# A change to a kernel

A Trainium2 kernel in raw Bass. Each change is traced through the code before it is run; then its result is given, and at the end why.

## The inputs

From the reference program:

~~~python
D_MODEL = 2048
BATCH = 1
SEQ = 256
DEPTH = 1
DEC_BATCH = 8
DEC_SEQ = 4
PAST_LEN = 2048
PAGE_SIZE = 128
D_MIX = D_MODEL
D_CONV = D_MIX // 2
D_POOL = D_MIX - D_CONV
CONV_HEADS = 8
CONV_WIDTH = 31
POOL_WINDOWS = (2, 4, 8, 16)
N_POOL_GROUPS = len(POOL_WINDOWS)
POOL_GROUP_DIM = D_POOL // N_POOL_GROUPS
POOL_MAX_W = max(POOL_WINDOWS)
N_EXPERT_GROUPS = 4
EXPERTS_PER_GROUP = 8
N_EXPERTS = N_EXPERT_GROUPS * EXPERTS_PER_GROUP
TOP_K_IN_GROUP = 2
D_EXPERT = 512
PROJ_COLS = 2 * D_CONV + D_POOL
EPS = 1e-6
kernel_name = "hymba_conv_pool_hiermoe_step"
_drawn_inputs = setup_inputs
def setup_inputs(seed: int = 0) -> dict:
    key = jax.random.key(seed)
    ks = jax.random.split(key, 24)
    f = jnp.float32
    nrm = lambda k, shape, s: jax.random.normal(k, shape, f) * s
    return {
        "x_prompt": nrm(ks[0], (BATCH, SEQ, D_MODEL), 1.0),
        "x_sample": nrm(ks[1], (DEC_BATCH, DEC_SEQ, D_MODEL), 1.0),
        "state_conv": nrm(ks[2], (DEPTH, DEC_BATCH, CONV_WIDTH - 1, D_CONV), 0.5),
        "state_pool": nrm(ks[3], (DEPTH, DEC_BATCH, POOL_MAX_W - 1, D_POOL), 1.0),
        "g_mix": 1.0 + nrm(ks[4], (DEPTH, D_MODEL), 0.02),
        "w_in": nrm(ks[5], (DEPTH, D_MODEL, PROJ_COLS), D_MODEL ** -0.5),
        "w_dw": nrm(ks[6], (DEPTH, CONV_WIDTH, D_CONV), CONV_WIDTH ** -0.5),
        "b_dw": nrm(ks[7], (DEPTH, D_CONV), 0.02),
        "ln_g": 1.0 + nrm(ks[8], (DEPTH, D_CONV), 0.02),
        "ln_b": nrm(ks[9], (DEPTH, D_CONV), 0.02),
        "w_pool": nrm(ks[10], (DEPTH, N_POOL_GROUPS, POOL_GROUP_DIM, POOL_GROUP_DIM), POOL_GROUP_DIM ** -0.5),
        "pool_scale": 1.0 + nrm(ks[11], (DEPTH, D_POOL), 0.1),
        "w_out": nrm(ks[12], (DEPTH, D_MIX, D_MODEL), 0.5 * D_MIX ** -0.5),
        "g_ffn": 1.0 + nrm(ks[13], (DEPTH, D_MODEL), 0.02),
        "w_rg": nrm(ks[14], (DEPTH, D_MODEL, N_EXPERT_GROUPS), D_MODEL ** -0.5),
        "b_rg": nrm(ks[15], (DEPTH, N_EXPERT_GROUPS), 0.01),
        "w_re": nrm(ks[16], (DEPTH, D_MODEL, N_EXPERTS), D_MODEL ** -0.5),
        "b_re": nrm(ks[17], (DEPTH, N_EXPERTS), 0.01),
        "w_gate": nrm(ks[18], (DEPTH, N_EXPERTS, D_MODEL, D_EXPERT), D_MODEL ** -0.5),
        "w_up": nrm(ks[19], (DEPTH, N_EXPERTS, D_MODEL, D_EXPERT), D_MODEL ** -0.5),
        "w_down": nrm(ks[20], (DEPTH, N_EXPERTS, D_EXPERT, D_MODEL), D_EXPERT ** -0.5),
        "g_final": 1.0 + nrm(ks[21], (D_MODEL,), 0.02),
    }
def setup_inputs(seed=0):
    import zlib
    import numpy as np
    out = dict(_drawn_inputs(seed))
    spreads = {}
    factors = {'ln_g': 3.552, 'b_rg': 68.228, 'g_final': 21.127, 'ln_b': 10.268, 'b_re': 6.452}
    for name, (base, spread) in spreads.items():
        noise = np.random.default_rng([zlib.crc32(name.encode()), seed]).standard_normal(out[name].shape)
        drawn = base * np.exp(spread * noise) if base else spread * noise
        out[name] = __import__('jax').numpy.asarray(drawn.astype(out[name].dtype))
    for name, factor in factors.items():
        out[name] = (out[name] * factor).astype(out[name].dtype)
    return out
~~~

## The kernel

This version passes the check below. Parts that the changes do not touch are left out, as marked.

~~~python
import concourse.bass as bass
from concourse import mybir
from contextlib import ExitStack
F32 = mybir.dt.float32
I32 = mybir.dt.int32
ALU = mybir.AluOpType
ACT = mybir.ActivationFunctionType
AXX = mybir.AxisListType.X
P = 128
D = 2048
KT = D // P
SEQ, NSEQ, SLEN = 256, 8, 4
NS = NSEQ * SLEN
NTOK = SEQ + NS
TS = (128, 128, 32)
T0 = (0, 128, 256)
TT = len(TS)
LANDING = (2, 0, 1)
assert sum(TS) == NTOK and T0[2] == SEQ and TS[2] == NS
QC = D // 4
CT = 8
DC = CT * P
W, HC = 31, 30
PERC = 2 * W + 4
HP = 15
AEXT = HC + NTOK
ULINE = HP + SEQ + NSEQ * (HP + SLEN)
SM0 = HP + SEQ
NE, NG, EG = 32, 4, 8
FE = 512
NR = NG + NE
EPS = 1e-6
BIG = 1e30
BLK = 64
CAP = 64
OVP = (2 * NTOK // CAP + 1) // 2
PAIRS = NE // 2
# ... lines 38 to 44 stand in the diff
SELB = (0, 1, 7, 0)
PARTB = ((0, 1, 6, 7), (4, 5, 2, 3))
GU_WORDS = KT * 2 * FE
WD_WORDS = (FE // P) * D
O_HT = 0
O_UL = O_HT + KT * NTOK
O_HIST = O_UL + CT * ULINE
O_ST = O_HIST + CT * NSEQ * HC
O_PROW = O_ST + CT * NTOK
O_AW = O_PROW + DC
O_HW = O_AW + 2 * AEXT
O_ACC = O_HW + 2 * NSEQ * (HC + SLEN)
O_VW = O_ACC + 2 * NTOK
O_SG = O_VW + 2 * NTOK
assert O_SG + 2 * NTOK <= GU_WORDS and CT * NTOK <= GU_WORDS - O_AW
O_MIX = GU_WORDS
# ... lines 61 to 63 left out
O_YC = O_MIX + KT * NTOK
# ... lines 65 to 71 left out
WSLOT = KT * 2 * P
class Chain:
    def __init__(self, engine, sem):
        self.engine, self.sem, self.base, self.n = engine, sem, 0, 0
# ... lines 76 to 78 left out
    def link(self, ins):
        self.step(ins)
        self.engine.wait_ge(self.sem, self.base + self.n)
    def loop(self, i, per):
        self.start, self.per = self.base + self.n, per
        self.base, self.n = self.start + i * per, 0
    def end(self, times):
        assert self.n == self.per, (self.n, self.per)
        self.base, self.n = self.start + times * self.per, 0
def hybrid_decoder_step(nc, x_prompt, x_sample, state_conv, state_pool, g_mix, w_in, w_dw, b_dw, ln_g, ln_b,
# ... lines 89 to 91 left out
    with ctx:
        def sb(name, shape, dt=F32):
            return ctx.enter_context(nc.sbuf_tensor(name, shape, dt))
        def sem(name):
            return ctx.enter_context(nc.semaphore(name))
        yexp_dram = nc.dram_tensor("expert_rows", [NTOK * 4, D // 2], F32).ap()
        arena = sb("arena", [P, GU_WORDS + WD_WORDS])
        stage = sb("stage", [P, 2 * WSLOT])
        x1r = sb("x1r", [P, TT, D])
        xT = sb("xT", [P, KT * NTOK])
        ysb = sb("ysb", [P, 2, 2 * FE])
        x1w = sb("x1w", [P, 4 * NTOK])
        wr = sb("wr", [P, KT * NR])
        ident = sb("ident", [P, P])
        ones = sb("ones", [P, P])
        earlier = sb("earlier", [P, P])
        pv = sb("pv", [64, P])
        pvT = sb("pvT", [P, 64])
# ... lines 110 to 113 left out
        lns = sb("lns", [P, 4 * NTOK])
# ... lines 115 to 119 left out
        silu_table = sb("silu_table", [P, 1])
# ... lines 121 to 124 left out
        both = sb("both", [P, NR])
        preload = sb("preload", [P, 1])
# ... lines 127 to 132 left out
        bias = sb("bias", [P, NR])
# ... lines 134 to 164 left out
        cut = sb("cut", [P, 2 * 2 * TT, 1])
# ... lines 166 to 173 left out
        ps = [ctx.enter_context(nc.psum_tensor(f"bank{b}", [P, 512], F32)) for b in range(8)]
        def words(t, off, n, parts=P):
            return t[0:parts, off:off + n]
        def dyn(t, off, n, parts=P):
# ... lines 178 to 183 stand in the diff
        prow = words(arena, O_PROW, DC, 120)
        prod = words(arena, O_ST, 2 * NS * W).rearrange("p (c t w) -> p c t w", c=2, t=NS)
        sT = words(arena, O_ST, CT * NTOK).rearrange("p (j t) -> p j t", j=CT)
        aw = words(arena, O_AW, 2 * AEXT).rearrange("p (c t) -> p c t", c=2)
        hw = words(arena, O_HW, 2 * NSEQ * (HC + SLEN)).rearrange("p (c s t) -> p c s t", c=2, s=NSEQ)
        acc = words(arena, O_ACC, 2 * NTOK).rearrange("p (c t) -> p c t", c=2)
        vw = words(arena, O_VW, 2 * NTOK).rearrange("p (c t) -> p c t", c=2)
        sg = words(arena, O_SG, 2 * NTOK).rearrange("p (c t) -> p c t", c=2)
        sqw = words(arena, O_AW, CT * NTOK).rearrange("p (j t) -> p j t", j=CT)
        mixT = words(arena, O_MIX, KT * NTOK).rearrange("p (k t) -> p k t", k=KT)
        ws = words(arena, O_WS, 4 * ULINE).rearrange("p (a j t) -> p a j t", a=2, j=2)
        yc = words(arena, O_YC, CT * NTOK).rearrange("p (j t) -> p j t", j=CT)
        ak = words(arena, O_AK, CT * AK).rearrange("p (j t) -> p j t", j=CT)
        uk = words(arena, O_UK, CT * UK).rearrange("p (j t) -> p j t", j=CT)
        strow = words(arena, O_HT, 2 * DC, AK).rearrange("p (a c) -> p a c", a=2)
        wgu = words(arena, 0, GU_WORDS).rearrange("p (c g k f) -> p c g k f", c=2, g=2, k=8)
# ... lines 200 to 202 left out
        wsl = [words(stage, a * WSLOT, WSLOT).rearrange("p (k c) -> p k c", k=KT) for a in range(2)]
        xgT = words(stage, 0, D).rearrange("p (k s) -> p k s", k=KT)
        xTk = xT[:, :].rearrange("p (k t) -> p k t", k=KT)
# ... lines 206 to 214 left out
        diag = words(x1w, 0, TT * P).rearrange("p (t c) -> p t c", t=TT)
# ... lines 216 to 227 left out
        pgm, pgf, pbd, plg, plb, pps = (pvT[:, a:b] for a, b in ((0, 16), (16, 32), (32, 40), (40, 48), (48, 56), (56, 64)))
        x_in = [sem(f"x_in{t}") for t in range(TT)]
        pv_in = sem("pv_in")
# ... lines 231 to 237 left out
        slot_in = [sem(f"slot_in{a}") for a in range(2)]
# ... lines 239 to 248 left out
        work_ready = sem("work_ready")
# ... lines 250 to 260 left out
        rest_zero = sem("rest_zero")
# ... lines 262 to 266 left out
        pvT_mm = sem("pvT_mm")
        xT_mm = sem("xT_mm")
        rbc_mm = sem("rbc_mm")
        wdT_mm = sem("wdT_mm")
        hist_mm = sem("hist_mm")
        vg_mm = sem("vg_mm")
        u_mm = sem("u_mm")
        sum_mm = sem("sum_mm")
        sumsq_mm = sem("sumsq_mm")
        st_mm = sem("st_mm")
        wp_mm = sem("wp_mm")
        o_mm = sem("o_mm")
# ... lines 279 to 281 left out
        both_ready = sem("both_ready")
# ... lines 283 to 289 left out
        pvT_ready = sem("pvT_ready")
        xT_ready = sem("xT_ready")
        wdT_ready = sem("wdT_ready")
        hist_ready = sem("hist_ready")
        v_evac = sem("v_evac")
# ... lines 295 to 299 left out
        sq_ready = sem("sq_ready")
        st_ready = sem("st_ready")
        wp_ready = sem("wp_ready")
        mix_ready = sem("mix_ready")
# ... lines 304 to 310 left out
        y0_ready = sem("y0_ready")
        act_chain = sem("act_chain")
        dve_chain = sem("dve_chain")
# ... lines 314 to 319 stand in the diff
        sum_ready = sem("sum_ready")
        half_sq = sem("half_sq")
        var_ready = sem("var_ready")
        yn_ready = sem("yn_ready")
# ... lines 324 to 356 left out
        def _(sp):
            sp.dma_start(x1r[0:NS, 2, :], xs_rows).then_inc(x_in[2], 16)
            for t in range(2):
                sp.dma_start(x1r[:, t, :], x_prompt[0, T0[t]:T0[t] + P, :]).then_inc(x_in[t], 16)
            sp.dma_start(wsl[0][:, 0:KT // 2, :], win[:, 0:KT // 2, 0:COL]).then_inc(half_in, 16)
            sp.dma_start(wsl[0][:, KT // 2:KT, :], win[:, KT // 2:KT, 0:COL]).then_inc(slot_in[0], 16)
            sp.dma_start(wsl[1], win[:, :, DC:DC + COL]).then_inc(slot_in[1], 16)
            with sp.Fori(1, 4) as g:
                for a in range(2):
                    sp.wait_ge(vg_mm, 4 * g + 2 * a - 2)
                    sp.dma_start(wsl[a], win[:, :, bass.DynSlice(g * COL + a * DC, COL)]).then_inc(slot_in[a], 16)
            for c in range(4):
                sp.wait_ge(vg_mm if c < 2 else u_mm, 14 + 2 * c if c < 2 else 2 * c - 2)
                sp.dma_start(wsl[c % 2], win[:, :, 2 * DC + (3 - c) * COL:2 * DC + (4 - c) * COL]).then_inc(slot_in[c % 2], 16)
            sp.wait_ge(u_mm, 6)
            sp.dma_start(wsl[0][:, 0:CT, :], wpool).then_inc(slot_in[0], 16)
# ... lines 373 to 380 left out
            def load_wd_part(e, s, h, j):
                w = wdown[:, bass.DynSlice(e, 1), h, j, :].rearrange("p o d -> p (o d)")
                sp.dma_start(wdn[s][h][:, j * D:(j + 1) * D], w).then_inc(wd_in[s][h], 16)
# ... lines 384 to 386 left out
            for c in range(8):
                if c == 0:
                    sp.wait_ge(u_mm, CT)
                elif c == 1:
                    sp.wait_ge(wp_mm, CT)
                else:
                    sp.wait_ge(o_mm, 2 * c - 2)
                sp.dma_start(wsl[(c + 1) % 2], wout[:, :, c * COL:(c + 1) * COL]).then_inc(slot_in[(c + 1) % 2], 16)
# ... lines 395 to 399 left out
                if c == 6:
                    sp.wait_ge(mix_ready, CT)
                    load_wd_part(0, 0, 1, 1)
            sp.wait_ge(o_mm, KT - 2)
            load_wd_part(1, 1, 1, 0)
            load_wd_part(1, 1, 1, 1)
            sp.wait_ge(o_mm, KT)
# ... lines 407 to 455 left out
            for t in range(2):
                for c in range(2):
                    sp.dma_start(yg[:, t, c, :], by_token[T0[t]:T0[t] + P, c * D:(c + 1) * D]).then_inc(yg_in[t][c], 16)
            sp.wait_ge(gu_used, 4 * NE)
            for c in range(2):
                sp.dma_start(yq[:, c, :], by_token[SEQ:NTOK, c * D:(c + 1) * D].rearrange("t (q d) -> q t d", q=4)).then_inc(yq_in[c], 16)
            sp.wait_ge(yq_in[1], 16)
            sp.dma_start(gfin, g_final[None, :].to_broadcast([P, D])).then_inc(gfin_in, 16)
            sp.dma_start(gfq, g_final.rearrange("(q o d) -> q o d", q=4, o=1).to_broadcast([4, NS, QC])).then_inc(gfin_in, 16)
            sp.wait_ge(out_ready, 1)
            sp.dma_start(y_prompt[0, 0:P, :], yg[:, 0, 0, :]).then_inc(fin_out, 16)
            for c in range(2):
                sp.wait_ge(out_ready, 2 + c)
                sp.dma_start(y_prompt[0, P:SEQ, c * (D // 2):(c + 1) * (D // 2)],
                             yg[:, 1, 0, c * (D // 2):(c + 1) * (D // 2)]).then_inc(fin_out, 16)
# ... lines 471 to 474 left out
        def _(pe):
            def stay_awake(n, bank=1):
                for _ in range(n):
                    pe.matmul(ps[bank][:, 0:P], ones[:, :], ones[:, :], start=True, stop=True)
# ... lines 479 to 484 stand in the diff
                    if i:
                        pe.wait_ge(xT_ready, 4 * (i - 1) + b + 1)
# ... lines 487 to 505 stand in the diff
                    for j in (2 * b, 2 * b + 1):
                        for a in range(2):
                            o = (j % 2) * 240 + a * 120
                            last = pe.transpose(ps[HISTB[b]][:, o:o + 120], crow[:, a, j * P:(j + 1) * P], ident[0:120, 0:120])
                    last.then_inc(hist_mm, 1)
                for b in range(2):
                    pe.wait_ge(hist_ready, b + 1)
                    for j in range(4 * b, 4 * b + 4):
                        o = (j % 4) * 120
                        last = pe.transpose(ps[HISTB[4 + b]][:, o:o + 120], prow[:, j * P:(j + 1) * P], ident[0:120, 0:120])
                    last.then_inc(hist_mm, 1)
            def dense(bank, a, cc, rhs, order=range(KT), late=None, each=None, between=None):
                for n, k in enumerate(order):
                    if each:
                        pe.wait_ge(each, k + 1)
                    if late and n == KT // 2:
                        pe.wait_ge(*late)
                    if between and n == KT // 2:
                        between()
                    last = pe.matmul(ps[bank][:, 0:NTOK], wsl[a][:, k, cc * P:(cc + 1) * P], rhs[:, k, :],
                                     start=(n == 0), stop=(n == KT - 1))
# ... lines 527 to 537 stand in the diff
                    pe.wait_ge(slot_in[a], 16 * g + 16)
                    if a:
                        pe.wait_ge(v_evac, 2 * g + 1)
                    for cc in range(2):
                        dense(2 * a + cc, a, cc, hT).then_inc(vg_mm, 1)
                pe.wait_ge(v_evac, 2 * g + 2)
            def channel_sum(bank, parts):
                for j in range(2):
                    last = pe.matmul(ps[bank][:, 0:NTOK], ones[:, :], parts[:, j, :], start=(j == 0), stop=(j == 1))
                return last
            def pool_inputs(m):
                c, r = m % 2, m // 2
                pe.wait_ge(slot_in[c], 16 * (5 + r))
                if r == 0:
                    pe.wait_ge(v_evac if c == 0 else g_evac, CT)
                else:
                    pe.wait_ge(u_evac[c], 2)
                for cc in range(2):
                    dense(2 * c + cc, c, cc, hT).then_inc(u_mm, 1)
            pool_inputs(0)
            pool_inputs(1)
            pool_inputs(2)
            pe.wait_ge(sum_ready, 1)
            channel_sum(4, sqw[:, 4:6, :]).then_inc(sum_mm, 1)
            pool_inputs(3)
            pe.wait_ge(sq_ready, 1)
            channel_sum(5, sqw[:, 0:2, :]).then_inc(sumsq_mm, 1)
            pe.wait_ge(keep_ready, CT // 2)
            pe.wait_ge(hist_ready, 6)
            for b in range(2):
                for j in range(4 * b, 4 * b + 4):
                    last = pe.transpose(ps[6 + b][0:AK, (j % 4) * P:(j % 4 + 1) * P], ak[:, j, :], ident[:, :])
                last.then_inc(st_mm, 1)
            pe.wait_ge(u_evac[0], 4)
            pe.wait_ge(u_evac[1], 4)
            for b in range(2):
                for j in range(4 * b, 4 * b + 4):
                    last = pe.transpose(ps[2 + b][0:UK, (j % 4) * P:(j % 4 + 1) * P], uk[:, j, :], ident[:, :])
                last.then_inc(st_mm, 1)
            pe.wait_ge(slot_in[0], 16 * 7)
            pe.wait_ge(nmean_ready, 1)
            pe.wait_ge(var_ready, 1)
            for i in range(CT):
                g, dd = NG - 1 - i // 2, i % 2
                pe.wait_ge(s_ready, 2 * (i // 2) + 2)
                if i >= 2:
                    pe.wait_ge(wp_ready, i - 1)
                for a in range(2):
                    last = pe.matmul(ps[4 + i % 2][:, 0:NTOK], wsl[0][:, 2 * g + a, dd * P:(dd + 1) * P], sT[:, 2 * g + a, :],
                                     start=(a == 0), stop=(a == 1))
                last.then_inc(wp_mm, 1)
            pe.wait_ge(wp_ready, CT)
            pooled_first = tuple(range(CT, KT)) + tuple(range(CT))
            def router(n):
                for j in range(2):
                    pe.wait_ge(x1_ready[j], n + 1)
                    last = pe.matmul(ps[5][BLK * j:BLK * j + NR, 0:NTOK], wr3[:, 2 * n + j, :], xTk[:, 2 * n + j, :],
                                     start=False, stop=(n == KT // 2 - 1))
                return last
            def square_sums(parts):
                for part in parts:
                    for t in range(TT):
                        pe.matmul(ps[7][0:TS[t], t:t + 1], part[:, T0[t]:T0[t] + TS[t]], ones[:, 0:1], start=False, stop=False)
            def first_squares():
                pe.matmul(ps[7][:, 0:TT], zero[:, :], ones[:, 0:TT], start=True, stop=False)
# ... lines 603 to 605 left out
            def token_rows(i):
# ... lines 607 to 609 left out
                for q in range(4):
                    last = pe.transpose(ps[ROWB[i % len(ROWB)]][0:TS[t], q * P:(q + 1) * P],
                                        xTk[:, 4 * o + q, T0[t]:T0[t] + TS[t]], ident[:, :])
                last.then_inc(row_mm, 1)
            for n in range(KT):
                a = 1 - n % 4 // 2
                if n % 2 == 0:
                    pe.wait_ge(slot_in[a], 16 * (n // 4) + (16 * 7 if a else 16 * 8))
                if n >= 2:
                    pe.wait_ge(x1_ready[n % 2], n // 2)
                if n == 0:
                    dense(0, a, 0, mixT, order=pooled_first, late=(mix_ready, CT)).then_inc(o_mm, 1)
                    pe.wait_ge(st_ready, 4)
                    pe.wait_ge(wrs_ready, 1)
                    pe.matmul(ps[5][:, 0:NTOK], zero[:, :], mixT[:, 0, :], start=True, stop=False)
                else:
                    dense(n % 2, a, n % 2, mixT, between=first_squares if n == KT - 1 else None).then_inc(o_mm, 1)
                if n >= 2 and n % 2 == 0:
                    router(n // 2 - 1)
            token_rows(0)
            router(KT // 2 - 1).then_inc(router_mm, 1)
            pe.wait_ge(x1_squared, KT // 2 + 1)
            square_sums((sq_pair[1][:, 1, :],))
            pe.matmul(ps[7][:, 0:TT], zero[:, :], ones[:, 0:TT], start=False, stop=True).then_inc(norm_mm, 1)
            token_rows(1)
            token_rows(2)
            pe.wait_ge(both_ready, 1)
            pe.wait_ge(logT_ready, 1)
            for t in range(TT):
                last = pe.matmul(ps[6][0:TS[t], t * NR:(t + 1) * NR], logT[:, T0[t]:T0[t] + TS[t]], both[0:BLK + NR, :], start=True, stop=True)
# ... lines 640 to 657 left out
            pe.wait_ge(rest_zero, 2)
# ... lines 659 to 745 left out
            for t in range(2):
# ... lines 747 to 750 left out
                for m in range(2):
# ... lines 752 to 755 left out
                    for h in range(2):
                        pe.matmul(ps[PARTB[t][2 * m + h]][:, :], lastT[BLK * h:BLK * (h + 1), T0[t]:T0[t] + P],
                                  ylast[BLK * h:BLK * (h + 1), 512 * m:512 * (m + 1)], start=(t == 0), stop=True).then_inc(part_mm, 1)
# ... lines 759 to 769 left out
        def _(act):
            vecs = ((g_mix, 0, 16), (g_ffn, 16, 32), (b_dw, 32, 40), (ln_g, 40, 48), (ln_b, 48, 56), (pool_scale, 56, 64))
            for v, a, b in vecs:
                act.dma_start(pv[a:b, :], v[0].rearrange("(j p) -> j p", p=P)).then_inc(pv_in, 16)
# ... lines 774 to 787 stand in the diff
                    act.copy(vw[:, cc, :], ps[cc][:, 0:NTOK]).then_inc(v_evac, 1)
            def gates(g):
                for cc in range(2):
# ... lines 791 to 797 stand in the diff
            act.copy(wdT3[:, :, W:32].rearrange("p j o -> p (j o)"), pbd).then_inc(wdT_ready, 1)
            for b in range(4):
                act.wait_ge(hist_mm, b + 1)
                act.copy(words(arena, O_HIST + 480 * b, 480), ps[HISTB[b]][:, 0:480]).then_inc(hist_ready, 1)
            for b in range(2):
                act.wait_ge(hist_mm, 5 + b)
                for j in range(4):
                    dst = uline[:, 4 * b + j, SM0:ULINE].rearrange("p (s t) -> p s t", s=NSEQ)[:, :, 0:HP]
                    last = act.copy(dst, ps[HISTB[4 + b]][:, 120 * j:120 * (j + 1)].rearrange("p (s t) -> p s t", s=NSEQ))
                last.then_inc(hist_ready, 1)
            gates(0)
            with act.Fori(1, 4) as g:
                values(g)
                gates(g)
            def pool_line(n):
                c, j = n % 4, CT - 2 - 2 * (n // 2) + n % 2
                act.wait_ge(u_mm, n + 1)
                act.copy(uline[:, j, HP:SM0], ps[c][:, 0:SEQ])
                act.copy(uk[:, j, :], ps[c][:, SEQ - HP:NTOK])
                act.copy(uline[:, j, SM0:ULINE].rearrange("p (s t) -> p s t", s=NSEQ)[:, :, HP:HP + SLEN],
                         ps[c][:, SEQ:NTOK].rearrange("p (s t) -> p s t", s=NSEQ)).then_inc(u_evac[c // 2], 1)
            for n in range(6):
                pool_line(n)
            act.wait_ge(sum_mm, 1)
            act.activation(nmean[:, :], ps[4][:, 0:NTOK], ACT.Copy, scale=-1.0 / DC).then_inc(nmean_ready, 1)
            act.wait_ge(centred, 1)
            act.activation(words(arena, O_AW, CT * NTOK), words(arena, O_YC, CT * NTOK), ACT.Square).then_inc(squared, 1)
            pool_line(6)
            pool_line(7)
            act.wait_ge(var_ready, 1)
            act.activation(lnr[:, :], lnv[:, :], ACT.Sqrt).then_inc(sqrt_done, 1)
            for i in range(CT):
                act.wait_ge(wp_mm, i + 1)
                j = CT - 2 - 2 * (i // 2) + i % 2
                act.activation(mixT[:, CT + j, :], ps[4 + i % 2][:, 0:NTOK], ACT.Copy, scale=pps[:, j:j + 1]).then_inc(wp_ready, 1)
            act.activation(silu_table[:, :], ones[:, 0:1], ACT.Silu)
            act.wait_ge(yn_ready, 1)
            for j in range(CT):
                act.activation(mixT[:, j, :], yc[:, j, :], ACT.Silu, bias=plb[:, j:j + 1], scale=plg[:, j:j + 1]).then_inc(mix_ready, 1)
            for n, (b, r) in enumerate(((6, AK), (7, AK), (2, UK), (3, UK))):
                act.wait_ge(st_mm, n + 1)
                act.copy(strow[0:r, n // 2, (n % 2) * 512:(n % 2 + 1) * 512], ps[b][0:r, :]).then_inc(st_ready, 1)
            act.wait_ge(st_ready, 4)
            act.dma_start(conv_p[0, 0], strow[0:HC, 0, :]).then_inc(st_out, 16)
            act.dma_start(conv_s[0, :, HC - SLEN:HC, :], strow[HC:AK, 0, :]).then_inc(st_out, 16)
            act.dma_start(pool_p[0, 0], strow[0:HP, 1, :]).then_inc(st_out, 16)
            act.dma_start(pool_s[0, :, HP - SLEN:HP, :], strow[HP:UK, 1, :]).then_inc(st_out, 16)
            act.activation(preload[:, :], ones[:, 0:1], ACT.Sqrt)
            def token_square(n, j0, j1):
# ... lines 847 to 850 left out
                act.activation(sq_pair[n % 2][:, j0:j1, :], xTk[:, 2 * n + j0:2 * n + j1, :], ACT.Square).then_inc(x1_squared, 1)
            def token_rows(i):
                o, t = i // TT, i % TT
                act.wait_ge(row_mm, i + 1)
                act.copy(x1p[0:TS[t], t, 32 * o:32 * o + 32, :],
                         ps[ROWB[i % len(ROWB)]][0:TS[t], :].rearrange("r (p k) -> r p k", k=KT)).then_inc(row_evac, 1)
# ... lines 857 to 862 left out
            act.activation(sq[:, :], va[:, :], ACT.Sqrt).then_inc(sqrt_done, 1)
# ... lines 864 to 870 left out
            for q in range(4):
                act.copy(x1q[NS * q:NS * (q + 1), :].rearrange("r (p k) -> r p k", k=KT), x1p[0:NS, 2, 32 * q:32 * (q + 1), :]).then_inc(x1q_ready, 1)
            def pair(i, first=False, last=False):
                for s in range(2):
# ... lines 875 to 878 left out
                    act.activation(sl_sb[:, :], ps[4 + s][:, 0:256], ACT.Silu).then_inc(sl_ready, 1)
                    act.wait_ge(at_mm, n + 1)
                    act.copy(aT[:, :], ps[6][:, 0:256]).then_inc(aT_ready, 1)
                    if first and s == 0:
                        act.wait_ge(dst_ready, 2)
                    if last and s == 1:
                        act.wait_ge(zero_out, 16)
                        act.wait_ge(last_down, 1)
                        act.activation(ylast[:, 0:512], ps[2][:, :], ACT.Copy, scale=dyn(wslot, n, 1)).then_inc(y0_ready, 1)
                        act.wait_ge(wd_used, 4 * n + 4)
                        act.activation(ylast[:, 512:1024], ps[3][:, :], ACT.Copy, scale=dyn(wslot, n, 1)).then_inc(y1_ready, 1)
                    else:
                        act.wait_ge(wd_used, 4 * n + 4)
                        act.activation(ysb[:, s, 0:512], ps[2][:, :], ACT.Copy, scale=dyn(wslot, n, 1)).then_inc(y0_ready, 1)
# ... lines 893 to 901 left out
            act.activation(preload[:, :], ones[:, 0:1], ACT.Sqrt).then_inc(act_over, 1)
            act.copy(x1n.rearrange("r (p k) -> r p k", k=KT), x1p[:, 1, :, :]).then_inc(x1n_ready, 1)
            def root(n, a, b):
                act.wait_ge(act_in, 5 + n)
                act.activation(sq[:, a:b], va[:, a:b], ACT.Sqrt).then_inc(sqrt_done, 1)
# ... lines 907 to 917 left out
        def _(dve):
            ch = Chain(dve, dve_chain)
            link = ch.link
            def rsqrt(v, root, r, tmp, n):
                dve.wait_ge(sqrt_done, n)
                link(dve.reciprocal(r, root))
# ... lines 924 to 937 stand in the diff
            dve.wait_ge(const_ready, 1)
# ... lines 939 to 955 stand in the diff
                for w in range(W):
                    for cc in range(2):
                        src, dst = aw[:, cc, w:w + SEQ], acc[:, cc, 0:SEQ]
                        fin = dyn(arena, O_YC + (2 * g + cc) * NTOK, SEQ)
                        if w == 0:
                            ins = dve.tensor_scalar(dst, src, wdw[:, cc, 0:1], wdw[:, cc, W:W + 1], ALU.mult, ALU.add)
                        else:
                            dve.wait_ge(conv_chain, PERC * g + 2 * w + cc - 1)
                            ins = dve.scalar_tensor_tensor(out=(fin if w == W - 1 else dst), in0=src, scalar=wdw[:, cc, w:w + 1],
                                                           in1=dst, op0=ALU.mult, op1=ALU.add)
                        ins.then_inc(conv_chain, 1)
                dve.wait_ge(prod_ready, 2 * g + 2)
                for cc in range(2):
                    dve.tensor_reduce(acc[:, cc, SEQ:NTOK], prod[:, cc, :, :], AXX, ALU.add).then_inc(conv_chain, 1)
                for cc in range(2):
                    dve.wait_ge(conv_chain, PERC * g + 2 * W + cc + 1)
                    dve.tensor_scalar(dyn(arena, O_YC + (2 * g + cc) * NTOK + SEQ, NS), acc[:, cc, SEQ:NTOK],
                                      wdw[:, cc, W:W + 1], None, ALU.add).then_inc(conv_chain, 1)
                dve.wait_ge(conv_chain, PERC * g + PERC)
                dve.wait_ge(keep_ready, g + 1)
            dve.wait_ge(conv_chain, 4 * PERC)
            dve.tensor_tensor(sqw[:, 0:4, :], yc[:, 0:4, :], yc[:, 4:8, :], ALU.add).then_inc(half_sum, 1)
            dve.wait_ge(half_sum, 1)
            dve.tensor_tensor(sqw[:, 4:6, :], sqw[:, 0:2, :], sqw[:, 2:4, :], ALU.add).then_inc(sum_ready, 1)
            dve.wait_ge(nmean_ready, 1)
            dve.tensor_tensor(yc, yc, nmean[:, None, :].to_broadcast([P, CT, NTOK]), ALU.add).then_inc(centred, 1)
            dve.wait_ge(squared, 1)
            dve.tensor_tensor(sqw[:, 0:4, :], sqw[:, 0:4, :], sqw[:, 4:8, :], ALU.add).then_inc(half_sq, 1)
            dve.wait_ge(half_sq, 1)
            dve.tensor_tensor(sqw[:, 0:2, :], sqw[:, 0:2, :], sqw[:, 2:4, :], ALU.add).then_inc(sq_ready, 1)
            dve.wait_ge(sumsq_mm, 1)
# ... lines 987 to 990 left out
            dve.tensor_tensor(yc, yc, nmean[:, None, :].to_broadcast([P, CT, NTOK]), ALU.mult).then_inc(yn_ready, 1)
# ... lines 992 to 1002 left out
            for n in range(KT):
                dve.wait_ge(o_mm, n + 1)
                dve.tensor_tensor(xTk[:, n, :], ps[n % 2][:, 0:NTOK], xTk[:, n, :], ALU.add).then_inc(x1_ready[n % 2], 1)
# ... lines 1006 to 1008 left out
            dve.tensor_copy(logT, ps[5][0:BLK + NR, 0:NTOK]).then_inc(logT_ready, 1)
            dve.wait_ge(norm_mm, 1)
            dve.tensor_scalar(va[:, :], ps[7][:, 0:TT], 1.0 / D, EPS, ALU.mult, ALU.add).then_inc(act_in, 1)
# ... lines 1012 to 1018 left out
            dve.wait_ge(dve_chain, ch.n)
# ... lines 1020 to 1105 left out
            def results_table():
# ... lines 1107 to 1114 left out
                dve.wait_ge(dve_chain, ch.n)
# ... lines 1116 to 1126 left out
                dve.tensor_copy(wslot[:, :], ps[7][:, BLK:BLK + NBLK]).then_inc(dst_ready, 1)
                dve.tensor_scalar(dst_i[:, :], ps[7][:, 0:NBLK], half[:, :], float(PAD), ALU.add, ALU.add).then_inc(dst_ready, 1)
            def rest_of_routing():
# ... lines 1130 to 1133 left out
                dve.wait_ge(dve_chain, ch.n)
# ... lines 1135 to 1156 left out
            def last_one_hot():
# ... lines 1158 to 1162 left out
                dve.tensor_copy(last_hot[0][:, :, BLK:P], last_hot[0][:, :, 0:BLK]).then_inc(last_ready, 1)
                link(dve.memset(lastP, 0.0))
            def pair(i, first=False, ahead=True, last=False):
                for s in range(2):
# ... lines 1167 to 1179 left out
                    if last and s == 0:
# ... lines 1181 to 1186 left out
                        dve.wait_ge(dve_chain, ch.n)
                        dve.sem_inc(lastT_ready, 1)
                    if not (last and s == 1):
                        dve.wait_ge(wd_used, 4 * n + 4)
                        dve.tensor_scalar(ysb[:, s, 512:1024], ps[3][:, :], dyn(wslot, n, 1), None, ALU.mult).then_inc(y1_ready, 1)
# ... lines 1192 to 1234 left out
        def _(pool):
            ch = Chain(pool, pool_chain)
# ... lines 1237 to 1243 left out
            pool.memset(ones[:, :], 1.0).then_inc(const_ready, 1)
# ... lines 1245 to 1262 left out
            pool.wait_ge(slot_in[0], 16)
# ... lines 1264 to 1268 left out
            pool.wait_ge(slot_in[1], 16)
            pool.dma_start(wr3[:, :, 0:NG], w_rg[0].rearrange("(k p) c -> p k c", p=P)).then_inc(wr_in, 16)
            pool.dma_start(wr3[:, :, NG:NR], w_re[0].rearrange("(k p) c -> p k c", p=P)).then_inc(wr_in, 16)
            pool.dma_start(bias[:, 0:NG], b_rg[0:1, :].to_broadcast([P, NG])).then_inc(bias_in, 16)
            pool.dma_start(bias[:, NG:NR], b_re[0:1, :].to_broadcast([P, NE])).then_inc(bias_in, 16)
            pool.dma_start(gfp[:, :], g_ffn[0].rearrange("(p k) -> p k", p=P)).then_inc(gfp_in, 16)
            pool.dma_start(conv_s[0, :, 0:HC - SLEN, :], state_conv[0, :, SLEN:HC, :]).then_inc(old_out, 16)
            pool.dma_start(pool_s[0, :, 0:HP - SLEN, :], state_pool[0, :, SLEN:HP, :]).then_inc(old_out, 16)
            pool.wait_ge(wdT_ready, 2)
            pool.wait_ge(hist_ready, 4)
            with pool.Fori(0, 4) as g:
                ch.loop(g, 1)
                pool.tensor_copy(wdw[:, :, :], dyn(wdT, 64 * g, 64).rearrange("p (c w) -> p c w", c=2))
                pool.tensor_copy(hw[:, :, :, 0:HC], dyn(arena, O_HIST + 2 * NSEQ * HC * g, 2 * NSEQ * HC)
                                 .rearrange("p (c s t) -> p c s t", c=2, s=NSEQ)).then_inc(work_ready, 1)
                pool.wait_ge(glu_ready, 2 * g + 2)
                pool.sem_inc(waited, 1)
                link(pool.tensor_copy(hw[:, :, :, HC:HC + SLEN], aw[:, :, HC + SEQ:AEXT].rearrange("p c (s t) -> p c s t", s=NSEQ)))
                for cc in range(2):
                    first_taps = hw[:, cc, :, 0:SLEN]
                    windows = bass.AP(first_taps.tensor, first_taps.offset, [first_taps.ap[0], [HC + SLEN, NSEQ], [1, SLEN], [1, W]])
                    taps = wdw[:, cc, 0:W][:, None, None, :].to_broadcast([P, NSEQ, SLEN, W])
                    pool.tensor_tensor(prod[:, cc, :, :].rearrange("p (s t) w -> p s t w", s=NSEQ), windows, taps,
                                       ALU.mult).then_inc(prod_ready, 1)
                pool.tensor_copy(dyn(arena, O_AK + 2 * AK * g, 2 * AK).rearrange("p (c t) -> p c t", c=2),
                                 aw[:, :, AEXT - AK:AEXT]).then_inc(keep_ready, 1)
                pool.wait_ge(conv_chain, PERC * (g + 1))
            ch.end(4)
            for m in range(NG):
                g = NG - 1 - m
                pool.wait_ge(u_evac[m % 2], 2 * (m // 2) + 2)
                x = uline[:, 2 * g:2 * g + 2, :]
                src, n = x, 1
                for step in range(g + 1):
# ... lines 1303 to 1306 left out
                ch.step(pool.tensor_tensor(src[:, :, HP:HP + n - 1], src[:, :, HP:HP + n - 1],
# ... lines 1308 to 1315 left out
            pool.wait_ge(yn_ready, 1)
# ... lines 1317 to 1370 left out
~~~

## The check

Each version is built for the chip and then run in the instruction-level simulator with its race detector on. The run must end, and the outputs must be finite and agree with the reference within bounds. A version can fail by a data race, a semaphore race, a deadlock, NaN or inf, wrong values, a read of memory that it has not written, or a refusal by the build. The simulator fills memory that was never written with NaN and refuses most reads of bytes that still belong to an earlier tile.

## Change 1, to the kernel above

~~~diff
--- before.py
+++ after.py
@@ -38,7 +38,6 @@
 NBLK = 2 * (PAIRS + OVP)
 PAD = 4096
 AWAKE_START = (7, 4, 2)
-AWAKE_SCALE = 8
 HISTB = (4, 6, 7, 5, 4, 6)
 AWAKE_ROUTE = (4, 2)
 ROWB = (2, 3, 4, 0, 1)
@@ -178,6 +177,8 @@
             return t[0:parts, bass.DynSlice(off, n)]
         nmean, lnv, lnr, lnt = (words(lns, a * NTOK, NTOK) for a in range(4))
         ylast = words(lns, 0, D // 2)
+        xg = [words(arena, o, CT * NTOK).rearrange("p (k t) -> p k t", k=CT) for o in (O_MIX, O_YC)]
+        rbc = words(lns, 0, NTOK)
         hT = words(arena, O_HT, KT * NTOK).rearrange("p (k t) -> p k t", k=KT)
         uline = words(arena, O_UL, CT * ULINE).rearrange("p (j t) -> p j t", j=CT)
         crow = words(arena, O_ST, 2 * DC, 120).rearrange("p (a c) -> p a c", a=2)
@@ -314,6 +315,8 @@
         conv_chain = sem("conv_chain")
         diag_ready = sem("diag_ready")
         hT_ready = sem("hT_ready")
+        xg_ready = sem("xg_ready")
+        rbc_ready = sem("rbc_ready")
         glu_ready = sem("glu_ready")
         centred = sem("centred")
         half_sum = sem("half_sum")
@@ -479,6 +482,9 @@
             pe.wait_ge(const_ready, 2)
             for i, t in enumerate(LANDING):
                 stay_awake(AWAKE_START[i], 6)
+                if i == TT - 1:
+                    pe.wait_ge(pv_in, 16 * 6)
+                    pe.transpose(ps[7][:, 0:64], pv[:, :], ident[0:64, 0:64]).then_inc(pvT_mm, 1)
                 pe.wait_ge(x_in[t], 16)
                 n = TS[t]
                 for b in range(4):
@@ -487,19 +493,29 @@
                     for k in range(4 * b, 4 * b + 4):
                         last = pe.transpose(ps[b][:, (k % 4) * n:(k % 4 + 1) * n], x1r[0:n, t, k * P:(k + 1) * P], ident[0:n, 0:n])
                     last.then_inc(xT_mm, 1)
-            pe.wait_ge(pv_in, 16 * 6)
-            pe.transpose(ps[7][:, 0:64], pv[:, :], ident[0:64, 0:64]).then_inc(pvT_mm, 1)
-            stay_awake(AWAKE_SCALE, 6)
-            pe.wait_ge(diag_ready, 1)
-            for t in range(TT):
-                last = pe.matmul(ps[4][:, T0[t]:T0[t] + TS[t]], ones[0:TS[t], :], diag[0:TS[t], t, 0:TS[t]], start=True, stop=True)
-            last.then_inc(rbc_mm, 1)
+            def scale_rows():
+                pe.wait_ge(diag_ready, 1)
+                for t in range(TT):
+                    last = pe.matmul(ps[4][:, T0[t]:T0[t] + TS[t]], ones[0:TS[t], :], diag[0:TS[t], t, 0:TS[t]], start=True, stop=True)
+                last.then_inc(rbc_mm, 1)
+            def values_unscaled(cc, between):
+                for k in range(KT):
+                    if cc == 0:
+                        pe.wait_ge(xg_ready, k + 1)
+                        if k == KT // 2:
+                            pe.wait_ge(slot_in[0], 16)
+                    if between and k == KT // 2:
+                        between()
+                    last = pe.matmul(ps[cc][:, 0:NTOK], wsl[0][:, k, cc * P:(cc + 1) * P], xg[k // CT][:, k % CT, :],
+                                     start=(k == 0), stop=(k == KT - 1))
+                return last
             def taps_and_states():
                 pe.wait_ge(wdr_in, 16)
                 for j in range(CT):
                     last = pe.transpose(ps[5][:, 32 * j:32 * j + W], wdr[:, j * P:(j + 1) * P], ident[0:W, 0:W])
                 last.then_inc(wdT_mm, 1)
                 pe.wait_ge(st_in, 16 * 3)
+                pe.wait_ge(rbc_ready, 1)
                 for b in range(4):
                     if b == 3:
                         pe.wait_ge(wdT_ready, 1)
@@ -527,11 +543,11 @@
                 return last
             pe.wait_ge(half_in, 16)
             for cc in range(2):
-                dense(cc, 0, cc, hT, late=(slot_in[0], 16) if cc == 0 else None, each=hT_ready if cc == 0 else None).then_inc(vg_mm, 1)
+                values_unscaled(cc, scale_rows if cc else None).then_inc(vg_mm, 1)
             taps_and_states()
             pe.wait_ge(slot_in[1], 16)
             for cc in range(2):
-                dense(2 + cc, 1, cc, hT).then_inc(vg_mm, 1)
+                dense(2 + cc, 1, cc, hT, each=hT_ready if cc == 0 else None).then_inc(vg_mm, 1)
             pe.wait_ge(v_evac, 2)
             with pe.Fori(1, 4) as g:
                 for a in range(2):
@@ -774,14 +790,17 @@
             act.wait_ge(const_ready, 2)
             act.activation(ssp[:, 0:1], ones[:, 0:1], ACT.Sqrt)
             for i, t in enumerate(LANDING):
+                if i == TT - 1:
+                    act.wait_ge(pvT_mm, 1)
+                    act.copy(pvT[:, :], ps[7][:, 0:64]).then_inc(pvT_ready, 1)
                 for b in range(4):
                     act.wait_ge(xT_mm, 4 * i + b + 1)
                     act.copy(xTk[:, 4 * b:4 * b + 4, T0[t]:T0[t] + TS[t]],
                              ps[b][:, 0:4 * TS[t]].rearrange("p (k t) -> p k t", k=4)).then_inc(xT_ready, 1)
             act.wait_ge(act_in, 1)
             act.activation(sq[:, :], va[:, :], ACT.Sqrt).then_inc(sqrt_done, 1)
-            act.wait_ge(pvT_mm, 1)
-            act.copy(pvT[:, :], ps[7][:, 0:64]).then_inc(pvT_ready, 1)
+            act.wait_ge(rbc_mm, 1)
+            act.copy(rbc, ps[4][:, 0:NTOK]).then_inc(rbc_ready, 1)
             def values(g):
                 for cc in range(2):
                     act.wait_ge(vg_mm, 4 * g + cc + 1)
@@ -791,7 +810,6 @@
                     act.wait_ge(vg_mm, 4 * g + cc + 3)
                     act.activation(sg[:, cc, :], ps[2 + cc][:, 0:NTOK], ACT.Sigmoid).then_inc(g_evac, 1)
                 act.wait_ge(glu_ready, 2 * g + 2)
-            values(0)
             act.wait_ge(wdT_mm, 1)
             act.copy(wdT3[:, :, 0:W], ps[5][:, 0:256].rearrange("p (j w) -> p j w", j=CT)[:, :, 0:W]).then_inc(wdT_ready, 1)
             act.wait_ge(pvT_ready, 1)
@@ -924,14 +942,20 @@
                 link(dve.tensor_tensor(tmp, r, r, ALU.mult))
                 link(dve.scalar_tensor_tensor(out=tmp, in0=tmp, scalar=-0.5, in1=v, op0=ALU.mult, op1=ALU.mult))
                 link(dve.scalar_tensor_tensor(out=r, in0=tmp, scalar=1.5, in1=r, op0=ALU.add, op1=ALU.mult))
-            for a, b in ((NS, 2 * NS), (2 * NS, P)):
-                dve.memset(x1r[a:b, 2, :], 0.0).then_inc(rest_zero, 1)
             link(dve.memset(ss[:, :], 0.0))
-            for t in LANDING:
+            def square_sum(t):
                 dve.wait_ge(x_in[t], 16)
                 n = TS[t]
-                link(dve.tensor_tensor_reduce(out=words(arena, O_MIX, D, n), in0=x1r[0:n, t, 0:D], in1=x1r[0:n, t, 0:D],
+                link(dve.tensor_tensor_reduce(out=words(arena, O_HW, D, n), in0=x1r[0:n, t, 0:D], in1=x1r[0:n, t, 0:D],
                                               scale=1.0, scalar=0.0, op0=ALU.mult, op1=ALU.add, accum_out=ss[0:n, t:t + 1]))
+            for t in LANDING[:-1]:
+                square_sum(t)
+            dve.wait_ge(pvT_ready, 1)
+            for k in range(KT):
+                if k % 4 == 0:
+                    dve.wait_ge(xT_ready, 4 * (TT - 1) + k // 4 + 1)
+                dve.tensor_scalar(xg[k // CT][:, k % CT, :], xTk[:, k, :], pgm[:, k:k + 1], None, ALU.mult).then_inc(xg_ready, 1)
+            square_sum(LANDING[-1])
             dve.tensor_scalar(va[:, :], ss[:, :], 1.0 / D, EPS, ALU.mult, ALU.add).then_inc(act_in, 1)
             dve.wait_ge(act_in, 1)
             rsqrt(va[:, :], sq[:, :], rs[:, :], tn[:, :], 1)
@@ -939,17 +963,19 @@
             for t in range(TT):
                 last = dve.tensor_scalar(diag[0:TS[t], t, 0:TS[t]], ident[0:TS[t], 0:TS[t]], rs[0:TS[t], t:t + 1], None, ALU.mult)
             last.then_inc(diag_ready, 1)
-            dve.wait_ge(pvT_ready, 1)
-            dve.wait_ge(rbc_mm, 1)
+            dve.wait_ge(rbc_ready, 1)
+            dve.wait_ge(xg_ready, KT)
             for k in range(KT):
-                if k % 4 == 0:
-                    dve.wait_ge(xT_ready, 4 * (TT - 1) + k // 4 + 1)
-                dve.scalar_tensor_tensor(out=hT[:, k, :], in0=xTk[:, k, :], scalar=pgm[:, k:k + 1], in1=ps[4][:, 0:NTOK],
-                                         op0=ALU.mult, op1=ALU.mult).then_inc(hT_ready, 1)
-            dve.tensor_tensor(both[:, :], ident[:, 0:NR], ident[:, BLK:BLK + NR], ALU.add).then_inc(both_ready, 1)
+                dve.tensor_tensor(hT[:, k, :], xg[k // CT][:, k % CT, :], rbc, ALU.mult).then_inc(hT_ready, 1)
+            for cc in range(2):
+                dve.wait_ge(vg_mm, cc + 1)
+                dve.tensor_tensor(vw[:, cc, :], ps[cc][:, 0:NTOK], rbc, ALU.mult).then_inc(v_evac, 1)
+            for a, b in ((NS, 2 * NS), (2 * NS, P)):
+                dve.memset(x1r[a:b, 2, :], 0.0).then_inc(rest_zero, 1)
             with dve.Fori(0, 4) as g:
                 for cc in range(2):
                     dve.wait_ge(g_evac, 2 * g + cc + 1)
+                    dve.wait_ge(v_evac, 2 * g + cc + 1)
                     dve.tensor_tensor(aw[:, cc, HC:AEXT], vw[:, cc, :], sg[:, cc, :], ALU.mult).then_inc(glu_ready, 1)
                 dve.wait_ge(glu_ready, 2 * g + 2)
                 dve.wait_ge(work_ready, g + 1)
~~~

### Trace

Step 1. Hunks in order.
- `AWAKE_SCALE` is dropped.
- `xg` is two 8x288-word views at `O_MIX` and `O_YC`. `rbc` is words 0..287 of `lns`, the bytes of `nmean`.
- New semaphores: `xg_ready`, `rbc_ready`.
- PE: the pv transpose into bank 7 moves before the last landing tile.
- PE: `scale_rows` (bank 4) and `values_unscaled` (banks 0, 1) replace the head. `taps_and_states` gains a wait on `rbc_ready`.
- PE: the value pass uses `xg`; the gate pass takes `each=hT_ready`.
- ACT: the pvT copy moves earlier, a bank 4 to `rbc` copy is added, and `values(0)` is removed.
- DVE: the square scratch moves to `O_HW`, and the `xg` products come before the last square sum.
- DVE: `hT` is formed from `xg` and `rbc`, `vw` is made by DVE for g=0, the `rest_zero` memsets move down, and the Fori gains a `v_evac` wait. The line writing `both` is removed.

Step 2. `AWAKE_SCALE` was used only by the removed `stay_awake(AWAKE_SCALE, 6)`. No printed use remains.

Step 3. Space for the views. O_UL=4608, ULINE=15+256+152=423, so O_HIST=7992, O_ST=9912, O_PROW=12216 and O_AW=13240. AEXT=318 gives O_HW=13876, O_ACC=14420, O_VW=14996 and O_SG=15572, ending at 16148. The scratch covers 13876..15923, inside GU_WORDS=16384. `xg[0]` is 16384..18687 and `xg[1]` is 20992..23295, inside 24576. The scratch and `xg` do not overlap each other.

Step 4. Can the new scratch meet another engine? `hw` is written by Pool after `wait_ge(hist_ready, 4)`. PE issues the history transposes after `rbc_ready`, which follows `rbc_mm`, `diag_ready` and every square sum. `sg` is written after `vg_mm` 3, which follows `hT_ready`. `acc` and the first `vw` are DVE's own, behind linked square sums. These orders hold.

Step 5. Start-up cycle test. At i=2 PE waits for `pv_in` 96 and transposes. ACT waits for `pvT_mm` 1, copies and raises `pvT_ready`, then copies banks to reach `xT_ready` 9..12. DVE finishes tiles 2 and 0, waits for `pvT_ready`, and for k=0,4,8,12 waits for 9,10,11,12. It then sums tile 1 and sends `act_in`; ACT returns the root; DVE raises `diag_ready`. PE needs `diag_ready` only at cc=1, k=8, after 16 `xg_ready`. No cycle exists there.

Step 6. Banks. PE writes bank 0 after `xg_ready` 1, which implies `xT_ready` 9, ACT's last read of bank 0. Bank 1 is written after `xg_ready` 16, implying 12. `scale_rows` opens groups in bank 4 while the bank 1 group is open; first_mm clears bits only in its own bank per the Trainium skill's "PSUM — Partial Sum Buffer", so the bank 1 sum survives. HISTB[0]=4 is written after `rbc_ready`, hence after ACT read bank 4. HISTB[2]=7 also follows the pvT copy, through DVE's `pvT_ready` wait and `diag_ready`.

Step 7. `xg` reads. DVE waits for `xg_ready` 16 before its first `hT` product, k=0, and the same value covers k=8 and k=15. PE waits for k+1 at cc=0, and cc=1 inherits 16. Conv output later overwrites `O_YC`, but DVE has then passed `wait_ge(vg_mm, 2)`, so PE's reads are finished. What the left-out lines place in `O_MIX` or `O_YC` early is not visible.

Step 8. `rbc` against `nmean`. DVE reads `rbc` for `hT` and `vw`; ACT writes `nmean` only after `sum_mm` 1, which depends on the four conv trips that come after. Each `vw` product has one PSUM input and one SBUF input, both fp32, with SBUF output; this is legal for VectorE.

Step 9. Does `v_evac` with two producers race? DVE makes 1 and 2. At g=0 DVE waits for 1 then 2, and PE waits for 2. ACT's first increment, in `values(1)`, follows `glu_ready` 2 in `gates(0)`, itself behind those DVE waits. At g=1 DVE waits for 3 and 4; at g=3 for 7 and 8. The later increments come only from ACT, and the final total is 8=CT. The counts fit.

Step 10. ACT writes `vw` in `values(1)` after `glu_ready` 2, when both DVE reads have ended. The chain count is also intact: one memset and three square sums are still linked.

Step 11. The moved memsets cover partitions 32..63 and 64..127 of `x1r` tile 2. The transposes read only 0:32 there, and PE's `wait_ge(rest_zero, 2)` comes much later. Both increments still occur.

Step 12. Removed block: `dve.tensor_tensor(both[:, :], ident[:, 0:NR], ident[:, BLK:BLK + NR], ALU.add).then_inc(both_ready, 1)`. Is it re-added elsewhere? The last hunk's plus lines are two waits, the `hT` product, the two-channel `vw` loop, the memset loop and the `v_evac` wait. Old and new counts (17 and 19) match the header, and no other hunk names `both`. The creation `both = sb("both", [P, NR])` and `both_ready = sem("both_ready")` remain.

Step 13. The consumer is unchanged: after `token_rows(2)`, PE runs `pe.wait_ge(both_ready, 1)` and then matmuls with `both[0:BLK + NR, :]`. The only printed increment took the semaphore from 0 to 1; now it stays at 0. PE stops before the logits go to bank 6. DVE and ACT routing, the experts and the final output all hang behind it. A second increment in the unchanged left-out lines is not visible and nothing printed suggests one.

Step 14. Weighing. The early restructuring in steps 4 to 11 appears ordered, so execution should reach the router. There PE waits for a producer that the change deleted, on every schedule. The unwritten `both` would be a bad read, but the wait is met first, so the matmul never issues. The forecast is a hang at `both_ready`.

Verdict before the run: it deadlocks (chance of passing: 3 in 100).

### Result

The version deadlocked.

~~~text
DeadlockException: Deadlock detected!
simulate(): machine quiescent with 18 timeline(s) still parked — deadlock:
  core 0 I-1248: parked on SemWait { wait: SyncWait { sync_type: semaphore, id: 166, ant_name: Some("both_ready"), wait_mode: sem_ge_imm, wait_value: Some(1), wait_reg: None }, receive_overhead_ns: 12 }
  core 0 I-125: parked on SemWait { wait: SyncWait { sync_type: semaphore, id: 163, ant_name: Some("row_mm"), wait_mode: sem_ge_imm, wait_value: Some(6), wait_reg: None }, receive_overhead_ns: 0 }
  core 0 I-2352: parked on SemWait { wait: SyncWait { sync_type: semaphore, id: 163, ant_name: Some("row_mm"), wait_mode: sem_ge_imm, wait_value: Some(4), wait_reg: None }, receive_overhead_ns: 8 }
[cut]
~~~

## Trying a fix

Step 13 found this fault. The message parks I-1248 on `both_ready` with `wait_value: Some(1)`, which is PE's `pe.wait_ge(both_ready, 1)`; the rest of the list is cut. The repair must write `both` again and raise `both_ready` once, after `ident` is ready; the place before the Fori does that.

~~~diff
--- before.py
+++ after.py
@@ -971,4 +971,5 @@
                 dve.wait_ge(vg_mm, cc + 1)
                 dve.tensor_tensor(vw[:, cc, :], ps[cc][:, 0:NTOK], rbc, ALU.mult).then_inc(v_evac, 1)
+            dve.tensor_tensor(both[:, :], ident[:, 0:NR], ident[:, BLK:BLK + NR], ALU.add).then_inc(both_ready, 1)
             for a, b in ((NS, 2 * NS), (2 * NS, P)):
                 dve.memset(x1r[a:b, 2, :], 0.0).then_inc(rest_zero, 1)
~~~

The restored line is the old producer with its old count of 1, in DVE program order after the waits that already covered `ident`, so PE's wait is met and `both` holds written data. It touches no bank and no linked count. The risk is a second fault that the hang hid past the router, likely in the left-out lines; the trace's steps 4 to 11 found the early order sound, so passing is the likelier end. Chance of passing: 88 in 100.

The patched version passed the check.

The run confirms that the restored product and its single increment close the hang, and that the early restructuring passes the race detector; the patched version was not run on a chip. The patch cures the fault: `both` is written again, not merely signalled. It gives up no part of the change and adds no wait.

## Why change 1 failed

The deciding rule comes from the code and the run: a `wait_ge` whose increment no instruction can supply never ends. Before the change, the `both` product stood just before `with dve.Fori(0, 4) as g:`, so its data and its signal came long before the router used them.

A chip would hang too (not run): the Trainium skill's "Debugging Trainium Hangs" names unsatisfiable semaphore waits as a cause.

The trace in hindsight. The forecast was right. Step 12 decided it by listing the plus lines of the last hunk and finding no replacement for the `both` line, and step 13 followed the loss to its consumer. Both hold. Recounted: O_HW = 13876, scratch to 15923, `xg` to 23295, and the last hunk's 17 and 19 lines agree.

Steps 7 and 13 left doubts on unprinted lines. The failing run settles step 13: no hidden increment reached the wait. For step 7, the patched version keeps `xg` at `O_MIX` and `O_YC` and passes with the race detector on, so the check found no conflict with what the left-out lines place there.

To carry over. When a block is rewritten, check each removed line that raises a semaphore, whether or not its work belongs to the rewrite. Find where its write and its increment now occur, and match them with every surviving wait and read.
